# A change to a kernel

A Trainium2 kernel in Tile for eight cores. Each change is traced through the code before it is run; then its result is given, and at the end why.

## The inputs

From the reference program:

~~~python
D_MODEL = 1024
BATCH = 1
SEQ = 1024
DEPTH = 1
CHUNK = 64
SGU_CHUNK = 128
SGU_WIDTH = D_MODEL // 2
SGU_GROUPS = 4
SGU_GROUP_DIM = SGU_WIDTH // SGU_GROUPS
MLSTM_WIDTH = D_MODEL // 2
MLSTM_HEADS = 4
MLSTM_V_DIM = MLSTM_WIDTH // MLSTM_HEADS
MLSTM_QK_DIM = MLSTM_V_DIM // 2
QK_TOTAL = MLSTM_HEADS * MLSTM_QK_DIM
CONV_WIDTH = 4
MIX_WIDTH = SGU_WIDTH + MLSTM_WIDTH
IN_WIDTH = 2 * SGU_WIDTH + 2 * QK_TOTAL + 2 * MLSTM_WIDTH + 2 * MLSTM_HEADS
D_FF = ((8 * D_MODEL // 3 + 127) // 128) * 128
EPS = 1e-6
kernel_name = "hybrid_sgu_mlstm_macaron_block"
_drawn_inputs = setup_float32
def setup_float32(seed: int = 0) -> dict:
    key = jax.random.key(0)
    ks = jax.random.split(key, 24)
    def nrm(k, shape, scale):
        return jax.random.normal(k, shape, jnp.float32) * scale
    return {
        "x": nrm(ks[0], (BATCH, SEQ, D_MODEL), 1.0),
        "ffn1_norm": 1.0 + nrm(ks[1], (DEPTH, D_MODEL), 0.02),
        "ffn1_w_gate": nrm(ks[2], (DEPTH, D_MODEL, D_FF), D_MODEL ** -0.5),
        "ffn1_w_up": nrm(ks[3], (DEPTH, D_MODEL, D_FF), D_MODEL ** -0.5),
        "ffn1_w_down": nrm(ks[4], (DEPTH, D_FF, D_MODEL), D_FF ** -0.5),
        "mix_norm": 1.0 + nrm(ks[5], (DEPTH, D_MODEL), 0.02),
        "w_in": nrm(ks[6], (DEPTH, D_MODEL, IN_WIDTH), D_MODEL ** -0.5),
        "sgu_ln_g": 1.0 + nrm(ks[7], (DEPTH, SGU_WIDTH), 0.02),
        "sgu_ln_b": nrm(ks[8], (DEPTH, SGU_WIDTH), 0.02),
        "sgu_w": nrm(ks[9], (DEPTH, SGU_GROUPS, SGU_CHUNK, SGU_CHUNK), SGU_CHUNK ** -0.5),
        "sgu_b": 1.0 + nrm(ks[10], (DEPTH, SGU_GROUPS, SGU_CHUNK), 0.1),
        "conv_w": nrm(ks[11], (DEPTH, CONV_WIDTH, 2 * QK_TOTAL), CONV_WIDTH ** -0.5),
        "conv_b": nrm(ks[12], (DEPTH, 2 * QK_TOTAL), 0.02),
        "igate_b": nrm(ks[13], (DEPTH, MLSTM_HEADS), 0.1),
        "fgate_b": jnp.linspace(3.0, 6.0, MLSTM_HEADS, dtype=jnp.float32)[None, :]
                    + nrm(ks[14], (DEPTH, MLSTM_HEADS), 0.1),
        "mh_norm": 1.0 + nrm(ks[15], (DEPTH, MLSTM_WIDTH), 0.02),
        "w_out": nrm(ks[16], (DEPTH, MIX_WIDTH, D_MODEL), MIX_WIDTH ** -0.5),
        "ffn2_norm": 1.0 + nrm(ks[17], (DEPTH, D_MODEL), 0.02),
        "ffn2_w_gate": nrm(ks[18], (DEPTH, D_MODEL, D_FF), D_MODEL ** -0.5),
        "ffn2_w_up": nrm(ks[19], (DEPTH, D_MODEL, D_FF), D_MODEL ** -0.5),
        "ffn2_w_down": nrm(ks[20], (DEPTH, D_FF, D_MODEL), D_FF ** -0.5),
        "final_norm": 1.0 + nrm(ks[21], (D_MODEL,), 0.02),
    }
def setup_float32(seed=0):
    import zlib
    import numpy as np
    out = dict(_drawn_inputs(seed))
    spreads = {}
    factors = {'ffn1_norm': 5.295,
     'mix_norm': 3.153,
     'sgu_ln_g': 89.904,
     'sgu_ln_b': 94.918,
     'conv_b': 37.14,
     'igate_b': 200.0,
     'mh_norm': 200.0,
     'ffn2_norm': 36.043,
     'final_norm': 20.845,
     'sgu_b': 14.236}
    for name, (base, spread) in spreads.items():
        noise = np.random.default_rng([zlib.crc32(name.encode()), seed]).standard_normal(out[name].shape)
        drawn = base * np.exp(spread * noise) if base else spread * noise
        out[name] = __import__('jax').numpy.asarray(drawn.astype(out[name].dtype))
    for name, factor in factors.items():
        out[name] = (out[name] * factor).astype(out[name].dtype)
    return out
def setup_inputs():
    return {k: jnp.asarray(v).astype(jnp.bfloat16) for k, v in setup_float32(0).items()}
~~~

## The kernel

This version passes the check below. Parts that the changes do not touch are left out, as marked.

~~~python
import numpy as np
import ml_dtypes
from concourse import mybir, bass
from concourse.libnrt import (
    get_dma_mask_from_physical,
    PhysicalAddress,
    logical_to_physical_core_id,
)
BF = mybir.dt.bfloat16
F32 = mybir.dt.float32
ALU = mybir.AluOpType
ACTF = mybir.ActivationFunctionType
AX = mybir.AxisListType
POOL = mybir.EngineType.Pool
EPS = 1e-6
NT = 11
def input_shard_spec():
    s = {}
    for f in ("ffn1", "ffn2"):
        s[f + "_w_gate"] = (None, None, "hbm")
        s[f + "_w_up"] = (None, None, "hbm")
        s[f + "_w_down"] = (None, "hbm", None)
    s["x"] = (None, ("core_a", "core_b"), None)
    return s
def _peer(arm, r):
    lg = arm.logical - arm.logical % 8 + r
    ph = logical_to_physical_core_id(lg, arm.node_id_4)
    pa = PhysicalAddress.from_phys(ph, node_id=arm.node_id_4)
    return pa, get_dma_mask_from_physical(arm.pa.phys, ph)
def kernel(tc, ins, outs):
    nc = tc.nc
    out = outs[0]
    def after(inst, other, why):
        tc.add_manual_dep(
            inst.ins,
            other.ins.name,
            mybir.DependencyInfo(
                mybir.DependencyClass.Sync, mybir.DependencyReason.DATA
            ),
            reason=why,
        )
    bfn = ml_dtypes.bfloat16
# ... lines 43 to 56 left out
    e4_np = np.concatenate(
        [np.eye(4, dtype=np.float32), np.ones((4, 128), np.float32)], axis=1
    )
    nsel_np = np.zeros((4, 6, 128), np.float32)
    for h in range(4):
        nsel_np[h, h, :] = -1.0
        nsel_np[h, 4 + h // 2, 64 * (h % 2) : 64 * (h % 2) + 64] = -1.0
    cb_d = nc.inline_tensor(cb_np, name="cbd")
    idf_d = nc.inline_tensor(np.eye(4, dtype=np.float32), name="idfd")
    tab_d = nc.inline_tensor(tab_np, name="tabd")
    e4_d = nc.inline_tensor(e4_np, name="e4d")
    nsel_d = nc.inline_tensor(nsel_np.reshape(4, 768).astype(bfn), name="nseld")
    with tc.sbuf_pool(name="sb", bufs=1) as pool, tc.psum_pool(
        name="ps", bufs=8
    ) as psum:
        def T(shape, dt, name, tag=None, bufs=1):
            if tag:
                return pool.tile(shape, dt, name=name, tag=tag, bufs=bufs)
            return pool.tile(shape, dt, name=name)
        cnt = [0]
        def PS(dt=F32):
            cnt[0] += 1
            n = "p%d" % cnt[0]
            if dt == F32:
                return psum.tile([128, 512], F32, name=n, tag="ps")
            return psum.tile([128, 1024], BF, name=n, tag="ps")
        xo = T([128, 1024], BF, "xo")
        xpp = T([128, 1024], BF, "xpp", "xpp")
        xT = T([128, 2, 8, 128], BF, "xT")
        cb = T([128, 384], BF, "cb")
        ident, negm, ones = cb[:, 0:128], cb[:, 128:256], cb[:, 256:384]
        idf = T([4, 4], F32, "idf")
        tab = T([128, 32], F32, "tab")
        e4 = T([4, 132], F32, "e4")
        nsel = T([4, 768], BF, "nsel")
        half = T([128, 8], F32, "half")
        wg_ = T([128, 8, 1408], BF, "wg_")
        wu_ = T([128, 8, 1408], BF, "wu_")
# ... lines 95 to 98 left out
        halo = T([128, 8, 12], BF, "halo")
        stg = T([128, 8, 8], F32, "stg")
        cst = T([128, 8, 258], BF, "cst")
        allx = T([128, 8, 1024], BF, "allx")
        wz = T([128, 512], BF, "wz")
        nc.vector.memset(wz[:], 0.0)
        nc.vector.memset(half[:], -0.5)
        nc.gpsimd.memset(allx[:, 0:3, :], 0.0)
        nc.vector.memset(allx[:, 3:8, :], 0.0)
        nc.sync.dma_start(out=cb[:], in_=cb_d[:, :])
        apid = nc.scalar.partition_id()
        pid = nc.sync.partition_id()
        hb = apid % 2
        wdma = []
        def wload(o, i, gate=None):
            d = nc.sync.dma_start(out=o, in_=i)
            if len(wdma) >= 2:
                after(d, wdma[-2], "pace")
            if gate is not None:
                after(d, gate, "gate")
            wdma.append(d)
            return d
        def bc(dst, src):
            nc.sync.dma_start(out=dst, in_=src.partition_broadcast(128))
        def gload(name, src):
            g = T([128, 1024], BF, name, "gbt", 2)
            bc(g[:], src)
            return g
        def strided(dst, src):
            nc.sync.dma_start(
                out=dst, in_=src.rearrange("(c p) -> p c", p=128),
                allow_slow_non_contiguous=True,
            )
        nc.scalar.dma_start(out=xo[:], in_=ins["x"][0, bass.ds(hb * 128, 128), :])
        g1 = gload("g1", ins["ffn1_norm"][0])
        nc.scalar.dma_start(out=xpp[:], in_=ins["x"][0, bass.ds(128 - hb * 128, 128), :])
        nc.scalar.preload_act_table(ACTF.Silu)
        sgw = T([128, 4, 128], BF, "sgw", "tW")
        cw = T([128, 4, 5], BF, "cw")
        lng = T([128, 4], BF, "lng")
        lnb = T([128, 512], BF, "lnb", "tE")
        bsb = T([128, 512], BF, "bsb", "tyb")
# ... lines 141 to 193 left out
        gm = gload("gm", ins["mix_norm"][0])
        WI = ins["w_in"][0]
        def win_load(c0, c1, gate=None):
            return wload(
                win[:, :, c0:c1], WI[:, c0:c1].rearrange("(k p) c -> p k c", p=128), gate
            )
        win_load(2560, 2568)
        for c0 in (1280, 1024, 1536, 1792, 512, 768, 0, 256, 2048, 2304):
            win_load(c0, c0 + 256)
        def wo(k, n):
            return (wg_ if n == 0 else wu_)[:, k, 640:1152]
        def wo_load(k0, n, gate=None):
            wload(
                (wg_ if n == 0 else wu_)[:, k0 : k0 + 4, 640:1152],
                ins["w_out"][0, k0 * 128 : (k0 + 4) * 128, n * 512 : n * 512 + 512].rearrange(
                    "(k p) c -> p k c", p=128
                ),
                gate,
            )
        sqj = T([128, 1024], BF, "sqj")
        def rstd_of(ss, n, name, eps=EPS):
            w = ss.shape[-1]
            v = T([128, w], F32, name + "v")
            nc.gpsimd.tensor_scalar(v[:], ss, 1.0 / n, eps, ALU.mult, ALU.add)
            r = T([128, w], F32, name + "r")
            nc.gpsimd.tensor_tensor(r[:], v[:], half[:, 0:w], ALU.pow)
            return r
        def norm_begin(name):
            return (
                T([128, 2], F32, name + "ss"),
                T([128, 1024], F32, name + "xg", "xg"),
                name,
            )
        def norm_half(st, xin, g, n):
            ss, xg, _ = st
            c = slice(n * 512, n * 512 + 512)
            nc.scalar.activation(sqj[:, c], xin[:, c], ACTF.Square, accum_out=ss[:, n : n + 1])
            nc.vector.tensor_tensor(xg[:, c], xin[:, c], g[:, c], ALU.mult)
        def norm_rstd(st):
            ss, xg, name = st
            v = T([128, 1], F32, name + "u")
            nc.gpsimd.tensor_scalar(v[:], ss[:, 0:1], ss[:, 1:2], 1024.0 * EPS, ALU.add, ALU.add)
            r = T([128, 1], F32, name + "r")
            nc.gpsimd.tensor_tensor(r[:], v[:], half[:, 0:1], ALU.pow)
            return r
        def warm(n):
            p = PS()
            for _ in range(n):
                nc.tensor.matmul(p[:], wz[:, 0:128], wz[:], start=True, stop=True)
        def norm_T(st, dst):
            ss, xg, name = st
            r = norm_rstd(st)
            xn = T([128, 1024], BF, name + "xn", "xn")
            for q in range(2):
                s = slice(q * 512, q * 512 + 512)
                nc.vector.tensor_scalar(xn[:, s], xg[:, s], r[:, 0:1], 32.0, ALU.mult, ALU.mult)
                pt = PS(BF)
                for k in range(4):
                    kk = q * 4 + k
                    nc.tensor.transpose(
                        pt[:, k * 128 : k * 128 + 128],
                        xn[:, kk * 128 : kk * 128 + 128],
                        ident,
                    )
                src = pt[:, 0:512].rearrange("p (k t) -> p k t", k=4)
                if q == 0:
                    nc.scalar.copy(dst[:, 0:4, :], src)
                else:
                    nc.vector.tensor_copy(dst[:, 4:8, :], src)
        NS = 4
        def ffn_mm(p, j, o, t0, t1):
            c = slice(j * 128, j * 128 + 128)
            for w, oo in ((wg_, 0), (wu_, 256)):
                for k in range(8):
                    nc.tensor.matmul(
                        p[:, oo + t0 * 128 : oo + t1 * 128].rearrange(
                            "p (b t) -> p b t", b=t1 - t0
                        ),
                        w[:, k, c],
                        xT[:, t0:t1, k, :],
                        start=(k == 0),
                        stop=(k == 7),
                    )
        def ffn_act(name, p, j):
            sg = pool.tile([128, 256], F32, name=name + "sg%d" % j, tag="sg", bufs=2)
            nc.scalar.activation(sg[:], p[:, 0:256], ACTF.Silu)
            nc.vector.tensor_tensor(hff[:, j, :], sg[:], p[:, 256:512], ALU.mult)
        def ffn_up(name):
            ps = []
            for j in range(NS):
                p = PS()
                ffn_mm(p, j, 0, 0, 1)
                ps.append(p)
            for j in range(NS):
                ffn_mm(ps[j], j, 0, 1, 2)
                ffn_act(name, ps[j], j)
            for j in range(NS, NT):
                p = PS()
                ffn_mm(p, j, 0, 0, 2)
                ffn_act(name, p, j)
        def ffn_down(b, n):
            p = PS()
            for k in range(NT):
                nc.tensor.matmul(
                    p[:],
                    hff[:, k, b * 128 : b * 128 + 128],
                    wd_[:, k, n * 512 : n * 512 + 512],
                    start=(k == 0),
                    stop=(k == NT - 1),
                )
            return p
        shared = [recvP[:], halo[:], stg[:], cst[:], allx[:], xT[:, 1, :, :]]
        with tc.manual_schedule(engines={mybir.EngineType.PE, mybir.EngineType.Activation, mybir.EngineType.DVE, POOL}), tc.collective(replica_groups=[list(range(8))], shared_outs=shared, sems=10) as cc:
            s = cc.sems
            def pair_send(dst, src, sem):
                for arm in tc.SwitchCoreId([POOL], n=128):
                    cc.remote_dma(
                        dst, src, remote_sem=sem, pid=arm.pa.pnc ^ 1,
                        routing_id=arm.pa.rid, dma_engine_mask=0xFFFF,
                    )
                return cc.wait_inc(sem, 16, acquire=[dst])
            def ffn(name, resid, sems, dst, nst, g, xr):
                ffn_up(name)
                sp = T([128, 1024], BF, name + "sp", "xpp")
                for n in range(2):
                    c = slice(n * 512, n * 512 + 512)
                    p = ffn_down(1, n)
                    nc.vector.tensor_copy(sp[:, n * 512 : n * 512 + 256], p[:, 0:256])
                    nc.scalar.copy(sp[:, n * 512 + 256 : n * 512 + 512], p[:, 256:512])
                    w = pair_send(recvP[:, c], sp[:, c], sems[n])
                for n in range(2):
                    c = slice(n * 512, n * 512 + 512)
                    p = ffn_down(0, n)
                    nc.vector.scalar_tensor_tensor(
                        xr[:, c], recvP[:, c], 0.5, resid[:, c], ALU.mult, ALU.add
                    )
                    nc.vector.scalar_tensor_tensor(
                        dst[:, c], p[:], 0.5, xr[:, c], ALU.mult, ALU.add
                    )
                    norm_half(nst, dst, g, n)
                return w
            sta = norm_begin("n1a")
            for n in range(2):
                norm_half(sta, xo, g1, n)
            norm_T(sta, xT[:, 0, :, :])
            stb = norm_begin("n1b")
            for n in range(2):
                norm_half(stb, xpp, g1, n)
            norm_T(stb, xT[:, 1, :, :])
            diag = T([128, 4, 5, 128], BF, "diag")
            for c in range(4):
                nc.gpsimd.tensor_tensor(
# ... lines 346 to 357 left out
            v1 = T([128, 4, 129], BF, "v1")
            nc.gpsimd.memset(v1[:, :, 128:129], 1.0)
            hred = T([128, 4, 3], F32, "hred")
            wT = T([128, 4, 128], BF, "wT")
            Q = T([128, 512], F32, "Q")
            rsf = T([128, 4, 8], F32, "rsf")
            nc.gpsimd.tensor_copy(rsf[:], tab[:, 24:32].unsqueeze(1).to_broadcast([128, 4, 8]))
            x1 = T([128, 1024], F32, "x1", "x1")
            st2 = norm_begin("n2")
            xr1 = T([128, 1024], F32, "xr1", "xr")
            ffn("f1", xo, s[0:2], x1, st2, gm, xr1)
            nc.scalar.preload_act_table(ACTF.Softplus)
            wo_load(0, 0)
            wo_load(4, 0)
            g2 = gload("g2", ins["ffn2_norm"][0])
            pw = PS(BF)
            for g in range(4):
                nc.tensor.transpose(pw[:, g * 128 : g * 128 + 128], sgw[:, g, :], ident)
            nc.scalar.copy(wT[:], pw[:, 0:512].rearrange("p (g t) -> p g t", g=4))
            nc.gpsimd.memset(wT[64:128, :, 0:64], 0.0)
            pq = PS()
            for g in range(4):
                nc.tensor.matmul(
                    pq[:, g * 128 : g * 128 + 128], lnb[:, g * 128 : g * 128 + 128],
                    wT[:, g, :], start=True, stop=True,
                )
            warm(10)
            hT = T([128, 8, 128], BF, "hT")
            norm_T(st2, hT)
            pg = PS()
# ... lines 388 to 438 left out
            )
            w_stat = cc.wait_inc(s[3], inc, acquire=[stg[:]])
            wo_load(0, 1, w_stat)
            wo_load(4, 1, w_stat)
# ... lines 443 to 445 left out
            nc.scalar.activation(wge[:], wgt[:], ACTF.Exp)
            def tokmm(c0):
                p = PS()
                for k in range(8):
                    nc.tensor.matmul(
                        p[:], hT[:, k, :], win[:, k, c0 : c0 + 512],
                        start=(k == 0), stop=(k == 7),
                    )
                return p
            nc.vector.tensor_tensor(Q[:], pq[:], bsb[:], ALU.add)
            pvm = tokmm(1536)
            nc.vector.tensor_copy(v1[:, :, 0:128], pvm[:].rearrange("p (h v) -> p h v", h=4))
            hsel = T([128, 12, 8], F32, "hsel")
            nc.vector.tensor_tensor(
                hsel[:], halo[:].rearrange("p r c -> p c r"),
# ... lines 461 to 463 left out
                hred[:], hsel[:].rearrange("p (k t) r -> p k t r", k=4), AX.X, ALU.add
            )
            nc.vector.tensor_copy(qkr[:, :, 1:4], hred[:])
            q2 = T([128, 4, 128], BF, "q2")
            pcs_ = {}
            def conv(hf):
                pc = PS()
                for c in range(2):
                    ch = hf * 2 + c
                    nc.tensor.matmul(
                        pc[:, c * 128 : c * 128 + 128], diag[:, ch, 4, :], ones,
                        start=True, stop=False,
                    )
                    for j in (3, 2, 1, 0):
                        nc.tensor.matmul(
                            pc[:, c * 128 : c * 128 + 128], diag[:, ch, j, :],
                            qkr[:, ch, 1 + j : 129 + j], start=False, stop=(j == 0),
                        )
                pcs_[hf] = pc
            def conv_act(hf):
                pc = pcs_[hf]
                th = T([128, 256], F32, "th%d" % hf)
                nc.scalar.activation(th[:], pc[:, 0:256], ACTF.Tanh, scale=0.5)
                nc.vector.scalar_tensor_tensor(
                    q2[:, hf * 2 : hf * 2 + 2, :].rearrange("p c t -> p (c t)"),
                    th[:], 1.0, pc[:, 0:256], ALU.add, ALU.mult,
                )
            pu = PS()
            def u_mm(c):
                for k in range(8):
                    nc.tensor.matmul(
                        pu[:, c * 128 : c * 128 + 128], win[:, k, c * 128 : c * 128 + 128],
                        hT[:, k, :], start=(k == 0), stop=(k == 7),
                    )
            conv(1)
            conv(0)
            u_mm(0)
            conv_act(1)
            k2 = q2[:, 2:4, :]
            pkt = PS(BF)
            for c in range(2):
                nc.tensor.transpose(pkt[:, c * 128 : c * 128 + 128], k2[:, c, :], ident)
            kw = T([128, 4, 64], BF, "kw")
            nc.vector.scalar_tensor_tensor(
                kw[:], pkt[:, 0:256].rearrange("p (h d) -> p h d", h=4), 1.0 / 32,
                wge[:].unsqueeze(2).to_broadcast([128, 4, 64]), ALU.mult, ALU.mult,
            )
            u_mm(1)
            C = T([128, 2, 129], BF, "C")
            pcs = [PS(), PS()]
            for p_ in range(2):
                nc.tensor.matmul(
                    pcs[p_][:, 0:258], kw[:, 2 * p_ : 2 * p_ + 2, :].rearrange("p h d -> p (h d)"),
                    v1[:, 2 * p_ : 2 * p_ + 2, :].rearrange("p h v -> p (h v)"),
                    start=True, stop=True,
                )
            nc.vector.tensor_copy(C[0:64, 0, :], pcs[0][0:64, 0:129])
            nc.scalar.copy(C[0:64, 1, :], pcs[1][0:64, 0:129])
            nc.vector.tensor_copy(C[64:128, 0, :], pcs[0][64:128, 129:258])
            nc.scalar.copy(C[64:128, 1, :], pcs[1][64:128, 129:258])
            inc = cc.remote_dma_broadcast_einops(
                cst[:], C[:].rearrange("p a v -> p (a v)"), remote_sem=s[4],
                repeat="R p c -> S p R c",
            )
            w_state = cc.wait_inc(s[4], inc, acquire=[cst[:]])
            conv_act(0)
            lt, ng = tab[:, 8:16], tab[:, 16:24]
            def bh(a):
                return a.unsqueeze(1).to_broadcast([128, 4, 8])
# ... lines 533 to 571 left out
            nc.vector.scalar_tensor_tensor(fle[:], bcol, -1.0, mt[:], ALU.mult, ALU.subtract)
            Mt = T([4, 128], BF, "Mt")
            nc.vector.tensor_scalar(Mt[:], Mb[:], mpc[:, 0:1], None, ALU.max)
            alr = T([128, 2, 8], F32, "alr")
            nc.scalar.activation(alr[:], t3r[:], ACTF.Exp)
            fl_ = T([128, 4], F32, "fl_")
            nc.scalar.activation(fl_[:], fle[:], ACTF.Exp)
            pv = tokmm(512)
            pe_ = PS()
            for h in range(4):
                c = slice(h * 128, h * 128 + 128)
                nc.tensor.matmul(pe_[:, c], nsel[:, c], Mt[:], start=True, stop=False)
                nc.tensor.matmul(pe_[:, c], ident, negm, start=False, stop=True)
            ps2 = PS()
            for p_ in range(2):
                c = slice(p_ * 128, p_ * 128 + 128)
                nc.tensor.matmul(
                    ps2[:, c], nsel[:, 512 + p_ * 128 : 640 + p_ * 128], Mt[:], start=True, stop=True
                )
            pss = [PS(), PS()]
            for hh in range(2):
# ... lines 593 to 595 left out
                        pss[hh][:, p_ * 128 : p_ * 128 + 128], k2[lo : lo + 64, p_, :],
                        q2[lo : lo + 64, p_, :], start=True, stop=True,
                    )
            dg = T([128, 2, 7, 128], BF, "dg")
            for p_ in range(2):
                for r in range(7):
                    nc.vector.tensor_scalar(dg[:, p_, r, :], ident, alr[:, p_, r : r + 1], None, ALU.mult)
            E = T([128, 512], BF, "E", "tE")
# ... lines 604 to 610 left out
            W = T([128, 512], BF, "W", "tW")
            E_ = E[:].rearrange("p (a b t) -> p a b t", a=2, b=2)
            W_ = W[:].rearrange("p (a b t) -> p a b t", a=2, b=2)
# ... lines 614 to 622 left out
            )
            u_mm(2)
            u_mm(3)
            gv = T([128, 512], F32, "gv", "gv")
            nc.scalar.activation(gv[:], pv[:], ACTF.Gelu_apprx_tanh)
            bst = T([128, 6], F32, "bst")
            nc.vector.bn_stats(bst[:], gv[:])
            mv = T([128, 2], F32, "mv")
            nc.vector.bn_aggr(mv[:], bst[:])
            lr = rstd_of(mv[:, 1:2], 1.0, "ln")
            pcmb = PS()
            for p_ in range(2):
                for r in range(7):
                    nc.tensor.matmul(
                        pcmb[:, p_ * 129 : p_ * 129 + 129], dg[:, p_, r, :],
                        cst[:, r, p_ * 129 : p_ * 129 + 129], start=(r == 0), stop=(r == 6),
                    )
            Cs = T([128, 2, 129], BF, "Cs")
            nc.vector.tensor_copy(Cs[:], pcmb[:, 0:258].rearrange("p (a v) -> p a v", a=2))
            po_ = tokmm(2048)
            to = T([128, 512], F32, "to", "to2")
            nc.scalar.activation(to[:], po_[:], ACTF.Tanh, scale=0.5)
            uT = T([128, 512], BF, "uT")
            nc.scalar.activation(uT[:], pu[:], ACTF.Gelu_apprx_tanh)
            pn = [PS(), PS()]
            def pnh(h):
                return pn[h % 2][:, (h // 2) * 129 : (h // 2) * 129 + 129]
# ... lines 650 to 657 left out
                        pnh(h), q2s[lo : lo + 64, p_, :], Cs[lo : lo + 64, p_, :],
                        start=False, stop=True,
                    )
            Gt = to
            nc.vector.scalar_tensor_tensor(Gt[:], to[:], 1.0, mhh[:], ALU.add, ALU.mult)
            vn = T([128, 512], BF, "vn", "tmhn")
            nc.vector.tensor_scalar(vn[:], gv[:], mv[:, 0:1], lr[:, 0:1], ALU.subtract, ALU.mult)
            pP = PS()
            for g in range(4):
                c = slice(g * 128, g * 128 + 128)
# ... lines 668 to 698 left out
            nc.gpsimd.tensor_tensor(rs_[:], D2[:], half[:, 0:4], ALU.pow)
            yT = T([128, 8, 128], BF, "yT")
            mx = T([128, 512], F32, "mx", "gv")
            for g in range(2):
                c = slice(g * 128, g * 128 + 128)
                nc.vector.scalar_tensor_tensor(
                    mx[:, c], pP[:, c], lngf[:, g : g + 1], Q[:, c], ALU.mult, ALU.add
                )
            yb = T([128, 512], BF, "yb", "tyb")
            for h in range(4):
                c = slice(h * 128, h * 128 + 128)
                rsc = rs_[:, (h % 2) * 2 + h // 2 : (h % 2) * 2 + h // 2 + 1]
                if h < 2:
                    nc.vector.tensor_scalar(yb[:, c], nG[:, h, :], rsc, None, ALU.mult)
                else:
                    nc.scalar.mul(yb[:, c], nG[:, h, :], rsc)
            for g in range(2, 4):
                c = slice(g * 128, g * 128 + 128)
                nc.vector.scalar_tensor_tensor(
                    mx[:, c], pP[:, c], lngf[:, g : g + 1], Q[:, c], ALU.mult, ALU.add
                )
            nc.vector.tensor_tensor(
                yT[:, 0:4, :].rearrange("p g t -> p (g t)"), mx[:], uT[:], ALU.mult
            )
            warm(4)
            pyt = PS(BF)
            for h in range(4):
                c = slice(h * 128, h * 128 + 128)
                nc.tensor.transpose(pyt[:, c], yb[:, c], ident)
            nc.scalar.copy(yT[:, 4:6, :].rearrange("p g t -> p (g t)"), pyt[:, 0:256])
            nc.vector.tensor_copy(yT[:, 6:8, :].rearrange("p g t -> p (g t)"), pyt[:, 256:512])
            x2 = T([128, 1024], F32, "x2", "xr")
            st3 = norm_begin("n3")
            pw_o = [PS(), PS()]
            for n in range(2):
                for k in range(8):
                    nc.tensor.matmul(
                        pw_o[n][:], yT[:, k, :], wo(k, n), start=(k == 0), stop=(k == 7)
                    )
            for n in range(2):
                c = slice(n * 512, n * 512 + 512)
# ... lines 740 to 744 left out
            ffn_w("ffn2", {0: w_state, 1: w_state, 2: w_x, 3: w_x, 4: w_x, 5: w_x, 6: w_x})
            gf = gload("gf", ins["final_norm"][:])
            x3f = T([128, 1024], F32, "x3f", "x1")
            stf = norm_begin("nf")
            ffn("f2", x2, s[6:8], x3f, stf, gf, x2)
            rf = norm_rstd(stf)
            y = T([128, 1024], BF, "y", "xn")
            for n in range(2):
                c = slice(n * 512, n * 512 + 512)
                nc.vector.tensor_scalar(y[:, c], stf[1][:, c], rf[:, 0:1], 32.0, ALU.mult, ALU.mult)
            for arm in tc.SwitchCoreId([POOL], n=512):
                me = arm.logical % 8
                pa, mask = _peer(arm, 0)
                cc.remote_dma(
                    allx[:, me, :], y[:], remote_sem=s[8 if me < 4 else 9], pid=pa.pnc,
                    routing_id=pa.rid, dma_engine_mask=mask,
                )
                if me == 0:
                    cc.wait_inc(s[8], 64, acquire=[allx[:, 0:4, :]])
                    cc.wait_inc(s[9], 32, acquire=[allx[:, 4:8, :]])
        for h in range(2):
            nc.sync.dma_start(
                out=out[0, h * 512 : h * 512 + 512].rearrange("(r p) f -> p r f", r=4),
                in_=allx[:, h * 4 : h * 4 + 4], cond=(pid == 0), cond_hint=True,
            )
~~~

## The check

Each version is built for the chip and then run in the instruction-level simulator with its race detector on. The run must end, and the outputs must be finite and agree with the reference within bounds. A version can fail by a data race, a semaphore race, a deadlock, NaN or inf, wrong values, a read of memory that it has not written, or a refusal by the build. The simulator fills memory that was never written with NaN and refuses most reads of bytes that still belong to an earlier tile. Tile gives a tile its slot at its first write; tiles of one tag take their slots in the order in which the code first writes them, while other ready work may be reordered; a deadlock over slots is found when the kernel is built. The race detector takes semaphore waits and drains, with what follows from them, as order. Queue order serves between TensorE's matmuls and transposes, except in the row-tile case below; on another engine it does not order a compute instruction's write after an earlier compute instruction's read, whatever the distance. It also counts as data races, when nothing orders them, two engines on one PSUM bank and 32-partition quadrant, reads included; two matmuls from different row tiles of one tiling mode into one bank and quadrant; and two Pool instructions in which different Q7 cores both read or both write the same 16 partitions, the cores being counted from each operand's start partition. A wait on an engine's compute instruction covers its earlier compute instructions. Most reads of SBUF or PSUM bytes last written under another tensor's name are refused, padding included.

## Change 1, to the kernel above

~~~diff
--- before.py
+++ after.py
@@ -57,15 +57,15 @@
     e4_np = np.concatenate(
         [np.eye(4, dtype=np.float32), np.ones((4, 128), np.float32)], axis=1
     )
-    nsel_np = np.zeros((4, 6, 128), np.float32)
+    nsel_np = np.zeros((4, 3, 128), np.float32)
+    nsel_np[:, 0, :] = -1.0
     for h in range(4):
-        nsel_np[h, h, :] = -1.0
-        nsel_np[h, 4 + h // 2, 64 * (h % 2) : 64 * (h % 2) + 64] = -1.0
+        nsel_np[h, 1 + h // 2, 64 * (h % 2) : 64 * (h % 2) + 64] = -1.0
     cb_d = nc.inline_tensor(cb_np, name="cbd")
     idf_d = nc.inline_tensor(np.eye(4, dtype=np.float32), name="idfd")
     tab_d = nc.inline_tensor(tab_np, name="tabd")
     e4_d = nc.inline_tensor(e4_np, name="e4d")
-    nsel_d = nc.inline_tensor(nsel_np.reshape(4, 768).astype(bfn), name="nseld")
+    nsel_d = nc.inline_tensor(nsel_np.reshape(4, 384).astype(bfn), name="nseld")
     with tc.sbuf_pool(name="sb", bufs=1) as pool, tc.psum_pool(
         name="ps", bufs=8
     ) as psum:
@@ -88,7 +88,7 @@
         idf = T([4, 4], F32, "idf")
         tab = T([128, 32], F32, "tab")
         e4 = T([4, 132], F32, "e4")
-        nsel = T([4, 768], BF, "nsel")
+        nsel = T([4, 384], BF, "nsel")
         half = T([128, 8], F32, "half")
         wg_ = T([128, 8, 1408], BF, "wg_")
         wu_ = T([128, 8, 1408], BF, "wu_")
@@ -99,16 +99,15 @@
         halo = T([128, 8, 12], BF, "halo")
         stg = T([128, 8, 8], F32, "stg")
         cst = T([128, 8, 258], BF, "cst")
-        allx = T([128, 8, 1024], BF, "allx")
+        allx = T([128, 7, 1026], BF, "allx")
         wz = T([128, 512], BF, "wz")
         nc.vector.memset(wz[:], 0.0)
         nc.vector.memset(half[:], -0.5)
         nc.gpsimd.memset(allx[:, 0:3, :], 0.0)
-        nc.vector.memset(allx[:, 3:8, :], 0.0)
+        nc.vector.memset(allx[:, 3:7, :], 0.0)
         nc.sync.dma_start(out=cb[:], in_=cb_d[:, :])
-        apid = nc.scalar.partition_id()
         pid = nc.sync.partition_id()
-        hb = apid % 2
+        hb = pid % 2
         wdma = []
         def wload(o, i, gate=None):
             d = nc.sync.dma_start(out=o, in_=i)
@@ -129,10 +128,10 @@
                 out=dst, in_=src.rearrange("(c p) -> p c", p=128),
                 allow_slow_non_contiguous=True,
             )
-        nc.scalar.dma_start(out=xo[:], in_=ins["x"][0, bass.ds(hb * 128, 128), :])
+        nc.scalar.preload_act_table(ACTF.Silu)
+        nc.sync.dma_start(out=xo[:], in_=ins["x"][0, bass.ds(hb * 128, 128), :])
         g1 = gload("g1", ins["ffn1_norm"][0])
-        nc.scalar.dma_start(out=xpp[:], in_=ins["x"][0, bass.ds(128 - hb * 128, 128), :])
-        nc.scalar.preload_act_table(ACTF.Silu)
+        nc.sync.dma_start(out=xpp[:], in_=ins["x"][0, bass.ds(128 - hb * 128, 128), :])
         sgw = T([128, 4, 128], BF, "sgw", "tW")
         cw = T([128, 4, 5], BF, "cw")
         lng = T([128, 4], BF, "lng")
@@ -218,10 +217,10 @@
             r = T([128, w], F32, name + "r")
             nc.gpsimd.tensor_tensor(r[:], v[:], half[:, 0:w], ALU.pow)
             return r
-        def norm_begin(name):
+        def norm_begin(name, xg=None):
             return (
                 T([128, 2], F32, name + "ss"),
-                T([128, 1024], F32, name + "xg", "xg"),
+                T([128, 1024], F32, name + "xg", "xg", 1) if xg is None else xg,
                 name,
             )
         def norm_half(st, xin, g, n):
@@ -260,7 +259,6 @@
                     nc.scalar.copy(dst[:, 0:4, :], src)
                 else:
                     nc.vector.tensor_copy(dst[:, 4:8, :], src)
-        NS = 4
         def ffn_mm(p, j, o, t0, t1):
             c = slice(j * 128, j * 128 + 128)
             for w, oo in ((wg_, 0), (wu_, 256)):
@@ -278,12 +276,14 @@
             sg = pool.tile([128, 256], F32, name=name + "sg%d" % j, tag="sg", bufs=2)
             nc.scalar.activation(sg[:], p[:, 0:256], ACTF.Silu)
             nc.vector.tensor_tensor(hff[:, j, :], sg[:], p[:, 256:512], ALU.mult)
-        def ffn_up(name):
+        def ffn_up(name, NS, hook=None):
             ps = []
             for j in range(NS):
                 p = PS()
                 ffn_mm(p, j, 0, 0, 1)
                 ps.append(p)
+            if hook:
+                hook()
             for j in range(NS):
                 ffn_mm(ps[j], j, 0, 1, 2)
                 ffn_act(name, ps[j], j)
@@ -303,7 +303,7 @@
                 )
             return p
         shared = [recvP[:], halo[:], stg[:], cst[:], allx[:], xT[:, 1, :, :]]
-        with tc.manual_schedule(engines={mybir.EngineType.PE, mybir.EngineType.Activation, mybir.EngineType.DVE, POOL}), tc.collective(replica_groups=[list(range(8))], shared_outs=shared, sems=10) as cc:
+        with tc.manual_schedule(engines={mybir.EngineType.PE, mybir.EngineType.Activation, mybir.EngineType.DVE, POOL}), tc.collective(replica_groups=[list(range(8))], shared_outs=shared, sems=12) as cc:
             s = cc.sems
             def pair_send(dst, src, sem):
                 for arm in tc.SwitchCoreId([POOL], n=128):
@@ -312,14 +312,15 @@
                         routing_id=arm.pa.rid, dma_engine_mask=0xFFFF,
                     )
                 return cc.wait_inc(sem, 16, acquire=[dst])
-            def ffn(name, resid, sems, dst, nst, g, xr):
-                ffn_up(name)
+            def ffn(name, resid, sems, dst, nst, g, xr, NS, hook=None, mid=None, post=None):
+                ffn_up(name, NS, hook)
+                if mid:
+                    mid()
                 sp = T([128, 1024], BF, name + "sp", "xpp")
                 for n in range(2):
                     c = slice(n * 512, n * 512 + 512)
                     p = ffn_down(1, n)
-                    nc.vector.tensor_copy(sp[:, n * 512 : n * 512 + 256], p[:, 0:256])
-                    nc.scalar.copy(sp[:, n * 512 + 256 : n * 512 + 512], p[:, 256:512])
+                    nc.scalar.copy(sp[:, c], p[:])
                     w = pair_send(recvP[:, c], sp[:, c], sems[n])
                 for n in range(2):
                     c = slice(n * 512, n * 512 + 512)
@@ -331,6 +332,8 @@
                         dst[:, c], p[:], 0.5, xr[:, c], ALU.mult, ALU.add
                     )
                     norm_half(nst, dst, g, n)
+                    if post:
+                        post(n)
                 return w
             sta = norm_begin("n1a")
             for n in range(2):
@@ -339,7 +342,6 @@
             stb = norm_begin("n1b")
             for n in range(2):
                 norm_half(stb, xpp, g1, n)
-            norm_T(stb, xT[:, 1, :, :])
             diag = T([128, 4, 5, 128], BF, "diag")
             for c in range(4):
                 nc.gpsimd.tensor_tensor(
@@ -358,6 +360,11 @@
             v1 = T([128, 4, 129], BF, "v1")
             nc.gpsimd.memset(v1[:, :, 128:129], 1.0)
             hred = T([128, 4, 3], F32, "hred")
+            negm4 = T([128, 512], BF, "negm4")
+            nc.gpsimd.tensor_copy(
+                negm4[:].rearrange("p (h t) -> p h t", h=4),
+                negm.unsqueeze(1).to_broadcast([128, 4, 128]),
+            )
             wT = T([128, 4, 128], BF, "wT")
             Q = T([128, 512], F32, "Q")
             rsf = T([128, 4, 8], F32, "rsf")
@@ -365,23 +372,18 @@
             x1 = T([128, 1024], F32, "x1", "x1")
             st2 = norm_begin("n2")
             xr1 = T([128, 1024], F32, "xr1", "xr")
-            ffn("f1", xo, s[0:2], x1, st2, gm, xr1)
+            def sgu_consts():
+                pw = PS(BF)
+                for g in range(4):
+                    nc.tensor.transpose(pw[:, g * 128 : g * 128 + 128], sgw[:, g, :], ident)
+                nc.scalar.copy(wT[:], pw[:, 0:512].rearrange("p (g t) -> p g t", g=4))
+                nc.gpsimd.memset(wT[64:128, :, 0:64], 0.0)
+            ffn("f1", xo, s[0:2], x1, st2, gm, xr1, 2, lambda: norm_T(stb, xT[:, 1, :, :]), sgu_consts)
+            warm(11)
             nc.scalar.preload_act_table(ACTF.Softplus)
             wo_load(0, 0)
             wo_load(4, 0)
             g2 = gload("g2", ins["ffn2_norm"][0])
-            pw = PS(BF)
-            for g in range(4):
-                nc.tensor.transpose(pw[:, g * 128 : g * 128 + 128], sgw[:, g, :], ident)
-            nc.scalar.copy(wT[:], pw[:, 0:512].rearrange("p (g t) -> p g t", g=4))
-            nc.gpsimd.memset(wT[64:128, :, 0:64], 0.0)
-            pq = PS()
-            for g in range(4):
-                nc.tensor.matmul(
-                    pq[:, g * 128 : g * 128 + 128], lnb[:, g * 128 : g * 128 + 128],
-                    wT[:, g, :], start=True, stop=True,
-                )
-            warm(10)
             hT = T([128, 8, 128], BF, "hT")
             norm_T(st2, hT)
             pg = PS()
@@ -452,9 +454,7 @@
                         start=(k == 0), stop=(k == 7),
                     )
                 return p
-            nc.vector.tensor_tensor(Q[:], pq[:], bsb[:], ALU.add)
             pvm = tokmm(1536)
-            nc.vector.tensor_copy(v1[:, :, 0:128], pvm[:].rearrange("p (h v) -> p h v", h=4))
             hsel = T([128, 12, 8], F32, "hsel")
             nc.vector.tensor_tensor(
                 hsel[:], halo[:].rearrange("p r c -> p c r"),
@@ -464,6 +464,7 @@
                 hred[:], hsel[:].rearrange("p (k t) r -> p k t r", k=4), AX.X, ALU.add
             )
             nc.vector.tensor_copy(qkr[:, :, 1:4], hred[:])
+            nc.vector.tensor_copy(v1[:, :, 0:128], pvm[:].rearrange("p (h v) -> p h v", h=4))
             q2 = T([128, 4, 128], BF, "q2")
             pcs_ = {}
             def conv(hf):
@@ -498,35 +499,6 @@
             conv(1)
             conv(0)
             u_mm(0)
-            conv_act(1)
-            k2 = q2[:, 2:4, :]
-            pkt = PS(BF)
-            for c in range(2):
-                nc.tensor.transpose(pkt[:, c * 128 : c * 128 + 128], k2[:, c, :], ident)
-            kw = T([128, 4, 64], BF, "kw")
-            nc.vector.scalar_tensor_tensor(
-                kw[:], pkt[:, 0:256].rearrange("p (h d) -> p h d", h=4), 1.0 / 32,
-                wge[:].unsqueeze(2).to_broadcast([128, 4, 64]), ALU.mult, ALU.mult,
-            )
-            u_mm(1)
-            C = T([128, 2, 129], BF, "C")
-            pcs = [PS(), PS()]
-            for p_ in range(2):
-                nc.tensor.matmul(
-                    pcs[p_][:, 0:258], kw[:, 2 * p_ : 2 * p_ + 2, :].rearrange("p h d -> p (h d)"),
-                    v1[:, 2 * p_ : 2 * p_ + 2, :].rearrange("p h v -> p (h v)"),
-                    start=True, stop=True,
-                )
-            nc.vector.tensor_copy(C[0:64, 0, :], pcs[0][0:64, 0:129])
-            nc.scalar.copy(C[0:64, 1, :], pcs[1][0:64, 0:129])
-            nc.vector.tensor_copy(C[64:128, 0, :], pcs[0][64:128, 129:258])
-            nc.scalar.copy(C[64:128, 1, :], pcs[1][64:128, 129:258])
-            inc = cc.remote_dma_broadcast_einops(
-                cst[:], C[:].rearrange("p a v -> p (a v)"), remote_sem=s[4],
-                repeat="R p c -> S p R c",
-            )
-            w_state = cc.wait_inc(s[4], inc, acquire=[cst[:]])
-            conv_act(0)
             lt, ng = tab[:, 8:16], tab[:, 16:24]
             def bh(a):
                 return a.unsqueeze(1).to_broadcast([128, 4, 8])
@@ -572,21 +544,54 @@
             nc.vector.scalar_tensor_tensor(fle[:], bcol, -1.0, mt[:], ALU.mult, ALU.subtract)
             Mt = T([4, 128], BF, "Mt")
             nc.vector.tensor_scalar(Mt[:], Mb[:], mpc[:, 0:1], None, ALU.max)
+            Mt4 = T([4, 4, 128], BF, "Mt4")
+            nc.vector.tensor_tensor(
+                Mt4[:], Mt[:].unsqueeze(1).to_broadcast([4, 4, 128]),
+                e4[:, 0:4].unsqueeze(2).to_broadcast([4, 4, 128]), ALU.mult,
+            )
             alr = T([128, 2, 8], F32, "alr")
             nc.scalar.activation(alr[:], t3r[:], ACTF.Exp)
             fl_ = T([128, 4], F32, "fl_")
             nc.scalar.activation(fl_[:], fle[:], ACTF.Exp)
-            pv = tokmm(512)
+            conv_act(1)
+            k2 = q2[:, 2:4, :]
+            pkt = PS(BF)
+            for c in range(2):
+                nc.tensor.transpose(pkt[:, c * 128 : c * 128 + 128], k2[:, c, :], ident)
+            kw = T([128, 4, 64], BF, "kw")
+            nc.vector.scalar_tensor_tensor(
+                kw[:], pkt[:, 0:256].rearrange("p (h d) -> p h d", h=4), 1.0 / 32,
+                wge[:].unsqueeze(2).to_broadcast([128, 4, 64]), ALU.mult, ALU.mult,
+            )
+            u_mm(1)
+            C = T([128, 2, 129], BF, "C")
+            pcs = [PS(), PS()]
+            for p_ in range(2):
+                nc.tensor.matmul(
+                    pcs[p_][:, 0:258], kw[:, 2 * p_ : 2 * p_ + 2, :].rearrange("p h d -> p (h d)"),
+                    v1[:, 2 * p_ : 2 * p_ + 2, :].rearrange("p h v -> p (h v)"),
+                    start=True, stop=True,
+                )
+            nc.vector.tensor_copy(C[0:64, 0, :], pcs[0][0:64, 0:129])
+            nc.scalar.copy(C[0:64, 1, :], pcs[1][0:64, 0:129])
+            nc.vector.tensor_copy(C[64:128, 0, :], pcs[0][64:128, 129:258])
+            nc.scalar.copy(C[64:128, 1, :], pcs[1][64:128, 129:258])
+            inc = cc.remote_dma_broadcast_einops(
+                cst[:], C[:].rearrange("p a v -> p (a v)"), remote_sem=s[4],
+                repeat="R p c -> S p R c",
+            )
+            w_state = cc.wait_inc(s[4], inc, acquire=[cst[:]])
+            conv_act(0)
             pe_ = PS()
-            for h in range(4):
-                c = slice(h * 128, h * 128 + 128)
-                nc.tensor.matmul(pe_[:, c], nsel[:, c], Mt[:], start=True, stop=False)
-                nc.tensor.matmul(pe_[:, c], ident, negm, start=False, stop=True)
+            nc.tensor.matmul(pe_[:], ident, negm4[:], start=True, stop=False)
+            nc.tensor.matmul(
+                pe_[:], nsel[:, 0:128], Mt4[:].rearrange("p h t -> p (h t)"), start=False, stop=True
+            )
             ps2 = PS()
             for p_ in range(2):
                 c = slice(p_ * 128, p_ * 128 + 128)
                 nc.tensor.matmul(
-                    ps2[:, c], nsel[:, 512 + p_ * 128 : 640 + p_ * 128], Mt[:], start=True, stop=True
+                    ps2[:, c], nsel[:, 128 + p_ * 128 : 256 + p_ * 128], Mt[:], start=True, stop=True
                 )
             pss = [PS(), PS()]
             for hh in range(2):
@@ -596,6 +601,7 @@
                         pss[hh][:, p_ * 128 : p_ * 128 + 128], k2[lo : lo + 64, p_, :],
                         q2[lo : lo + 64, p_, :], start=True, stop=True,
                     )
+            pv = tokmm(512)
             dg = T([128, 2, 7, 128], BF, "dg")
             for p_ in range(2):
                 for r in range(7):
@@ -623,13 +629,29 @@
             )
             u_mm(2)
             u_mm(3)
+            po_ = tokmm(2048)
             gv = T([128, 512], F32, "gv", "gv")
             nc.scalar.activation(gv[:], pv[:], ACTF.Gelu_apprx_tanh)
+            to = T([128, 512], F32, "to", "to2")
+            nc.scalar.activation(to[:], po_[:], ACTF.Tanh, scale=0.5)
+            uT = T([128, 512], BF, "uT")
+            nc.scalar.activation(uT[:], pu[:], ACTF.Gelu_apprx_tanh)
             bst = T([128, 6], F32, "bst")
             nc.vector.bn_stats(bst[:], gv[:])
             mv = T([128, 2], F32, "mv")
             nc.vector.bn_aggr(mv[:], bst[:])
             lr = rstd_of(mv[:, 1:2], 1.0, "ln")
+            Gt = to
+            nc.vector.scalar_tensor_tensor(Gt[:], to[:], 1.0, mhh[:], ALU.add, ALU.mult)
+            vn = T([128, 512], BF, "vn", "tmhn")
+            nc.vector.tensor_scalar(vn[:], gv[:], mv[:, 0:1], lr[:, 0:1], ALU.subtract, ALU.mult)
+            pq = PS()
+            for g in range(4):
+                nc.tensor.matmul(
+                    pq[:, g * 128 : g * 128 + 128], lnb[:, g * 128 : g * 128 + 128],
+                    wT[:, g, :], start=True, stop=True,
+                )
+            nc.vector.tensor_tensor(Q[:], pq[:], bsb[:], ALU.add)
             pcmb = PS()
             for p_ in range(2):
                 for r in range(7):
@@ -639,11 +661,6 @@
                     )
             Cs = T([128, 2, 129], BF, "Cs")
             nc.vector.tensor_copy(Cs[:], pcmb[:, 0:258].rearrange("p (a v) -> p a v", a=2))
-            po_ = tokmm(2048)
-            to = T([128, 512], F32, "to", "to2")
-            nc.scalar.activation(to[:], po_[:], ACTF.Tanh, scale=0.5)
-            uT = T([128, 512], BF, "uT")
-            nc.scalar.activation(uT[:], pu[:], ACTF.Gelu_apprx_tanh)
             pn = [PS(), PS()]
             def pnh(h):
                 return pn[h % 2][:, (h // 2) * 129 : (h // 2) * 129 + 129]
@@ -658,10 +675,6 @@
                         pnh(h), q2s[lo : lo + 64, p_, :], Cs[lo : lo + 64, p_, :],
                         start=False, stop=True,
                     )
-            Gt = to
-            nc.vector.scalar_tensor_tensor(Gt[:], to[:], 1.0, mhh[:], ALU.add, ALU.mult)
-            vn = T([128, 512], BF, "vn", "tmhn")
-            nc.vector.tensor_scalar(vn[:], gv[:], mv[:, 0:1], lr[:, 0:1], ALU.subtract, ALU.mult)
             pP = PS()
             for g in range(4):
                 c = slice(g * 128, g * 128 + 128)
@@ -699,11 +712,18 @@
             nc.gpsimd.tensor_tensor(rs_[:], D2[:], half[:, 0:4], ALU.pow)
             yT = T([128, 8, 128], BF, "yT")
             mx = T([128, 512], F32, "mx", "gv")
-            for g in range(2):
+            for g in range(4):
                 c = slice(g * 128, g * 128 + 128)
                 nc.vector.scalar_tensor_tensor(
                     mx[:, c], pP[:, c], lngf[:, g : g + 1], Q[:, c], ALU.mult, ALU.add
                 )
+            nc.vector.tensor_tensor(
+                yT[:, 0:4, :].rearrange("p g t -> p (g t)"), mx[:], uT[:], ALU.mult
+            )
+            pw_o = [PS(), PS()]
+            for n in range(2):
+                for k in range(4):
+                    nc.tensor.matmul(pw_o[n][:], yT[:, k, :], wo(k, n), start=(k == 0), stop=False)
             yb = T([128, 512], BF, "yb", "tyb")
             for h in range(4):
                 c = slice(h * 128, h * 128 + 128)
@@ -712,28 +732,18 @@
                     nc.vector.tensor_scalar(yb[:, c], nG[:, h, :], rsc, None, ALU.mult)
                 else:
                     nc.scalar.mul(yb[:, c], nG[:, h, :], rsc)
-            for g in range(2, 4):
-                c = slice(g * 128, g * 128 + 128)
-                nc.vector.scalar_tensor_tensor(
-                    mx[:, c], pP[:, c], lngf[:, g : g + 1], Q[:, c], ALU.mult, ALU.add
-                )
-            nc.vector.tensor_tensor(
-                yT[:, 0:4, :].rearrange("p g t -> p (g t)"), mx[:], uT[:], ALU.mult
-            )
-            warm(4)
-            pyt = PS(BF)
+            pyt = [PS(BF), PS(BF)]
             for h in range(4):
-                c = slice(h * 128, h * 128 + 128)
-                nc.tensor.transpose(pyt[:, c], yb[:, c], ident)
-            nc.scalar.copy(yT[:, 4:6, :].rearrange("p g t -> p (g t)"), pyt[:, 0:256])
-            nc.vector.tensor_copy(yT[:, 6:8, :].rearrange("p g t -> p (g t)"), pyt[:, 256:512])
+                c = slice((h % 2) * 128, (h % 2) * 128 + 128)
+                nc.tensor.transpose(pyt[h // 2][:, c], yb[:, h * 128 : h * 128 + 128], ident)
+            nc.vector.tensor_copy(yT[:, 4:6, :].rearrange("p g t -> p (g t)"), pyt[0][:, 0:256])
+            nc.scalar.copy(yT[:, 6:8, :].rearrange("p g t -> p (g t)"), pyt[1][:, 0:256])
             x2 = T([128, 1024], F32, "x2", "xr")
             st3 = norm_begin("n3")
-            pw_o = [PS(), PS()]
             for n in range(2):
-                for k in range(8):
-                    nc.tensor.matmul(
-                        pw_o[n][:], yT[:, k, :], wo(k, n), start=(k == 0), stop=(k == 7)
+                for k in range(4, 8):
+                    nc.tensor.matmul(
+                        pw_o[n][:], yT[:, k, :], wo(k, n), start=False, stop=(k == 7)
                     )
             for n in range(2):
                 c = slice(n * 512, n * 512 + 512)
@@ -745,25 +755,38 @@
             ffn_w("ffn2", {0: w_state, 1: w_state, 2: w_x, 3: w_x, 4: w_x, 5: w_x, 6: w_x})
             gf = gload("gf", ins["final_norm"][:])
             x3f = T([128, 1024], F32, "x3f", "x1")
-            stf = norm_begin("nf")
-            ffn("f2", x2, s[6:8], x3f, stf, gf, x2)
-            rf = norm_rstd(stf)
-            y = T([128, 1024], BF, "y", "xn")
-            for n in range(2):
+            y = T([128, 1026], BF, "y")
+            stf = norm_begin("nf", y)
+            def gather(c0, c1, sems):
+                for arm in tc.SwitchCoreId([POOL], n=512):
+                    me = arm.logical % 8
+                    if me > 0:
+                        pa, mask = _peer(arm, 0)
+                        cc.remote_dma(
+                            allx[:, me - 1, c0:c1], y[:, c0:c1], remote_sem=sems[0 if me < 4 else 1],
+                            pid=pa.pnc, routing_id=pa.rid, dma_engine_mask=mask,
+                        )
+                    else:
+                        cc.wait_inc(sems[0], 48, acquire=[allx[:, 0:3, c0:c1]])
+                        cc.wait_inc(sems[1], 32, acquire=[allx[:, 3:7, c0:c1]])
+            def tail(n):
                 c = slice(n * 512, n * 512 + 512)
-                nc.vector.tensor_scalar(y[:, c], stf[1][:, c], rf[:, 0:1], 32.0, ALU.mult, ALU.mult)
-            for arm in tc.SwitchCoreId([POOL], n=512):
-                me = arm.logical % 8
-                pa, mask = _peer(arm, 0)
-                cc.remote_dma(
-                    allx[:, me, :], y[:], remote_sem=s[8 if me < 4 else 9], pid=pa.pnc,
-                    routing_id=pa.rid, dma_engine_mask=mask,
-                )
-                if me == 0:
-                    cc.wait_inc(s[8], 64, acquire=[allx[:, 0:4, :]])
-                    cc.wait_inc(s[9], 32, acquire=[allx[:, 4:8, :]])
-        for h in range(2):
-            nc.sync.dma_start(
-                out=out[0, h * 512 : h * 512 + 512].rearrange("(r p) f -> p r f", r=4),
-                in_=allx[:, h * 4 : h * 4 + 4], cond=(pid == 0), cond_hint=True,
-            )
+                if n == 0:
+                    gather(0, 512, s[8:10])
+                else:
+                    ss = stf[0]
+                    v = T([128, 1], F32, "fu")
+                    nc.gpsimd.tensor_scalar(v[:], ss[:, 0:1], ss[:, 1:2], 1024.0 * EPS, ALU.add, ALU.add)
+                    nc.gpsimd.tensor_tensor(y[:, 1024:1026].bitcast(F32), v[:], half[:, 0:1], ALU.pow)
+                    gather(512, 1026, s[10:12])
+            ffn("f2", x2, s[6:8], x3f, stf, gf, x2, 4, None, None, tail)
+            def blk(b):
+                t = y if b == 0 else allx[:, b - 1, :]
+                r = t[:, 1024:1026].bitcast(F32)
+                nc.vector.tensor_scalar(t[:, 0:1024], t[:, 0:1024], r, 32.0, ALU.mult, ALU.mult)
+                nc.sync.dma_start(
+                    out=out[0, b * 128 : b * 128 + 128, :], in_=t[:, 0:1024],
+                    cond=(pid == 0), cond_hint=True,
+                )
+            for b in range(8):
+                blk(b)
~~~

### Trace

1. Hunks in order.
 - `nsel` shrinks to [4,384].
 - `allx` becomes [128,7,1026]; its memsets are 0:3 on Pool and 3:7 on Vector.
 - `hb` comes from `pid`, and both `x` loads move to sync.
 - `norm_begin` accepts a given `xg`. `NS` becomes a parameter, with `hook`, `mid` and `post` callbacks.
 - `sems=12`. `sp` is copied by ScalarE alone.
 - `norm_T(stb)` moves into `hook`; `negm4` is new; the `wT` build moves into `mid`; `pq` and `Q` move far down.
 - The `v1` copy, `conv_act`, `kw`, `C` and broadcast block moves after the hidden gate lines.
 - `Mt4` is new and `pe_` is two matmuls. `pv`, `po_`, `to`, `uT`, `Gt` and `vn` move.
 - `pw_o` is split, and `pyt` is two banks.
 - The tail gathers unnormalised `y` plus the rstd bits, and `blk` scales in place.

2. `nsel`, `Mt4`, `pe_`. `Mt4[p,h,t] = Mt[p,t]*e4[p,h]`, with `e4[:, 0:4]` the identity. `nsel[:, 0:128]` is -1 in all four rows, so column (h,t) sums to -Mt[h,t], as before. `ps2` uses 128:256 and 256:384, which are slots 1 and 2 of the three. The output is 512 fp32, one bank. `start=True` is on the first matmul and covers all 512 columns; the second adds. `negm4` is copied from `cb` on Pool, SBUF to SBUF, and written in full before its read. Values agree.

3. First FFN. Does delaying `norm_T(stb, ...)` collide on tag "xg" with one buffer? Writers in order: n1a, n1b, n2. The n2 tile is first written in `norm_half(nst, ...)` inside `ffn`, after `ffn_up` has run the hook that reads n1b. `f1sp` takes "xpp" after `norm_half(stb, xpp, ...)`. PSUM: two `ps` tiles plus two `pt`, four of eight. `xT[:, 1]` is written by the hook before `ffn_mm(ps[j], j, 0, 1, 2)`. Closed by that order.

4. `sgu_consts` reads `sgw` (tag "tW"), and `W` is written much later. `wT` is complete before `pq`. `Q` reads `bsb` (tag "tyb") before `yb` is first written. Both tags keep their order.

5. `lnb` has tag "tE", one buffer, and `E` is `T([128, 512], BF, "E", "tE")`. The `pq` matmuls, which read `lnb`, now stand after `E` in the text. Does `E` wait for a read that waits for `E`? The first write of `E` needs `lnb` released, hence the four `pq` matmuls done. On TensorE, between `pe_` and `pq`, the printed order is `ps2`, `pss`, `pv`, `u_mm(2)`, `u_mm(3)`, `po_`, `pq`. Their operands are `nsel`, `Mt`, `k2`, `q2`, `hT`, `win`, `lnb`, `wT`; none comes from `E` or `W`. Data gives no cycle, so the question is PSUM slots.

6. Slots with the reader of `pe_` stalled on `E`. Earlier tiles: `pc(1)` and `pc(0)` go at `conv_act(1)` and `conv_act(0)`; `pkt` goes at `kw`; both `pcs` go at the `C` copies. All these stand before `E`. Held until `E` or after: `pu`, `pe_`, `ps2`, `pss` twice, `pv`. That is six. `po_` is the seventh and `pq` the eighth, and the pool has `bufs=8`. So `pq` can get a slot while ScalarE and VectorE are stalled; `lnb` is then released, `E` proceeds, and `pcmb` finds slots as those readers finish. It fits with none to spare. The lines around `E` (604 to 610, 614 to 622) and the gate lines are left out; a ninth PSUM tile held there would close the cycle. The printed lines show none.

7. Before that, `pc(1)`, `pc(0)` and `pu` are held across the hidden gate lines, leaving five slots. The count in those lines cannot be formed.

8. The moved `C` block. `wge` is written before, and `v1` columns 0:128 are copied before `pcs`. `w_state` is set before `ffn_w("ffn2", ...)`, whose body is partly left out. `pcs[0]` is read only by VectorE and `pcs[1]` only by ScalarE, so no bank is shared.

9. `pw_o`. Each bank starts at k=0 and continues with `start=False` for k 4 to 7. Transposes between go to the two `pyt` banks, so the has_written bits of `pw_o` are not cleared; the Trainium skill states clearing is per bank and quadrant. Live: two `pw_o`, two `pyt`, `pP`, `pn` at most: seven. `yT[:, 0:4]` precedes its matmuls.

10. Gather counts. Old waits were 64 for four near senders (16 each) and 32 for four senders of the far half, so the restricted mask gives 8 each. New: ranks 1 to 3 give 48; ranks 4 to 7 still give 32. Each half has its own pair: s[8], s[9], then s[10], s[11]. No increment of one half can meet the other's wait.

11. Does core 0 blocking in `tail(0)` on Pool hang the others? Both `pair_send` calls on each core precede the second loop, so no peer needs core 0's Pool then. Each peer reaches `gather(0, 512)` by itself. Ends without a cycle.

12. `y` bytes. Columns 0:512 are written at n=0 and sent; 512:1024 at n=1; 1024:1026 by the Pool `pow`, as one fp32 at byte 2048, 4-byte aligned. Rows of `allx` are 2052 bytes, a multiple of 4, so the fp32 view is aligned in every block. Index `me - 1` runs 0 to 6. `blk(b)` reads `allx[:, b - 1]`, b=1 to 7.

13. `blk(0)` writes `y` in place while a peer's DMA may still read it. Both are instructions on one tile, and Tile puts the wait for that write after the read. On core 0 the acquires cover 0:512 and 512:1026 of rows 0:3 and 3:7, all of `allx` that `blk` touches. On other cores `allx` is zero from the memsets, tail columns included, so 0 times 0 stays finite, and `cond` suppresses the store. The scalar column is outside the range written.

14. Precision: bf16 x·g, then an fp32 factor, then a bf16 store: one extra rounding. Space: `y` +2052, `negm4` +1024, `Mt4` +1024, `allx` -2020, `nsel` -768: about 1.3 KiB. Small.

15. Weighing. The arithmetic, semaphores and in-place tail close. The riskiest new access is the `lnb` read after `E` in the same slot; `bufs=8` closes it exactly, with independent operands for `pq`. The leading failure would be a slot deadlock at build through an unseen ninth tile. The forecast is a pass, with that reserve.

Verdict before the run: it passes the check (chance of passing: 64 in 100).

### Result

The version produced NaN or inf.

~~~text
concourse.bass_interp.WorkerFailure: Worker process crashed during simulation: 6 (exit code 1)
Worker 6 raised bass_rust.NonfiniteError: y_1439 has 1 nan elements, 0.0015199416342412452%
~~~

## Trying a fix

The message names one NaN element in `y_1439` on worker 6. One in 0.0015199416 percent is one in 65792, which is 128 x 514: the bf16 range `y[:, 512:1026]` that `gather(512, 1026, s[10:12])` sends. The `pow` writes an fp32 rstd over columns 1024 and 1025, and `cc.remote_dma` reads them as two bf16 values. The upper half is a finite bf16. The lower half is 16 bits of mantissa, and such a pattern is a NaN whenever its eight exponent bits are all ones and its fraction is not zero. The change's line with `y[:, 1024:1026].bitcast(F32)` set it off. The two columns can carry finite bf16 numbers and still keep the factor's precision: the rounded rstd and its remainder, summed in fp32 by `blk`. No other printed send carries raw bits. The split uses only ordinary operations and leaves the ranges sent and the counts alone.

~~~diff
--- before.py
+++ after.py
@@ -778,10 +778,15 @@
                     v = T([128, 1], F32, "fu")
                     nc.gpsimd.tensor_scalar(v[:], ss[:, 0:1], ss[:, 1:2], 1024.0 * EPS, ALU.add, ALU.add)
-                    nc.gpsimd.tensor_tensor(y[:, 1024:1026].bitcast(F32), v[:], half[:, 0:1], ALU.pow)
+                    fr = T([128, 1], F32, "fr")
+                    nc.gpsimd.tensor_tensor(fr[:], v[:], half[:, 0:1], ALU.pow)
+                    nc.gpsimd.tensor_copy(y[:, 1024:1025], fr[:])
+                    nc.gpsimd.tensor_tensor(y[:, 1025:1026], fr[:], y[:, 1024:1025], ALU.subtract)
                     gather(512, 1026, s[10:12])
             ffn("f2", x2, s[6:8], x3f, stf, gf, x2, 4, None, None, tail)
+            rb = T([128, 8], F32, "rb")
             def blk(b):
                 t = y if b == 0 else allx[:, b - 1, :]
-                r = t[:, 1024:1026].bitcast(F32)
+                r = rb[:, b : b + 1]
+                nc.vector.tensor_tensor(r, t[:, 1024:1025], t[:, 1025:1026], ALU.add)
                 nc.vector.tensor_scalar(t[:, 0:1024], t[:, 0:1024], r, 32.0, ALU.mult, ALU.mult)
                 nc.sync.dma_start(
~~~

Both columns now hold finite bf16 numbers, so the read of `y[:, 512:1026]` finds no NaN. Their fp32 sum keeps about 16 bits of the rstd, far finer than the bf16 output. `fr` and `rb` add 36 bytes per partition before padding. On cores other than 0 the sum over `allx` is zero plus zero. What remains is a fault that the NaN hid: a race, or the rounding of the unnormalised product. Neither looks likely. Chance of passing: 85 in 100.

The patched version passed the check.

The run confirms that two finite bf16 columns in place of the raw fp32 bits remove the NaN, and that the rounding fits the bounds; the patched version was not run on a chip. The patch removes the bit pattern that the check refuses and keeps the split gather. It satisfies the check rather than mends a wrong result: the raw bits would only have been copied and then read back as fp32. It gives up the exact fp32 rstd, adds two Pool instructions before the second send, and adds an add on VectorE to each `blk`. No other printed place needs mending.

## Why change 1 failed

The deciding rule follows from the failing and the passing run: the simulator tests the operand of a `cc.remote_dma` for finiteness in the dtype of the view through which it is read. A random low half has all eight exponent bits set in about 1 value in 256. That is about half a hit in a core's 128 partitions, and seven cores send.

Before the change, the fp32 factor `rf` was applied locally and `y` carried only rounded bf16 results, so no raw bits crossed a send.

On a chip only the checker's objection is missing: source and destination share a dtype, which the Trainium skill's DMA page counts as no cast, so the bits would be copied and `blk` would read them as fp32 (not run).

The trace in hindsight. Step 12 went wrong. It looked at `y[:, 1024:1026].bitcast(F32)` only for byte alignment and row pitch, and assumed that a send declared as bf16 could carry any bits unseen. The printed code shows `y = T([128, 1026], BF, "y")` and a send of `y[:, c0:c1]` with no bitcast, while the check's own list includes "NaN or inf". Counting the bit patterns of the low half over seven senders makes a hit very likely. Step 13 asked about finiteness only for the zeroed `allx` on other cores. It also calls the DMA that reads `y` a peer's: `cc.remote_dma` stands only in the arm for `me > 0`, so the reader is that core's own send, and core 0's `y` is never sent. The order that the step gives, the write after the read, stands. Step 15 says that the tail closes, which fails with step 12.

Step 11 rests on a false premise: `cc.wait_inc` as called there only declares a count and holds no engine, so core 0's Pool never blocks there. The conclusion of no cycle stands. Step 1 misplaces the `v1` copy: it moves only to just after `nc.vector.tensor_copy(qkr[:, :, 1:4], hred[:])`, still before the hidden gate lines; no later step rests on that. The slot deadlock feared in steps 5, 6 and 15 is not in evidence: the patched version keeps those lines and builds.

To carry over. When a change packs fp32 bits into the columns of a bf16 tile, check the dtype of the view through which every later transfer reads them: this simulator tests the operand of a `cc.remote_dma` for NaN in that dtype, and the low half of an fp32 can be one.
